# A change to a kernel

A Trainium2 kernel in raw Bass. Each change is traced through the code before it is run; then its result is given, and at the end why.

## The inputs

From the reference program:

~~~python
D_MODEL = 1024
BATCH = 1
SEQ = 512
DEPTH = 2
DEC_BATCH = 8
DEC_SEQ = 8
PAST_LEN = 4096
PAGE_SIZE = 128
EXPAND = 2
D_MIX = EXPAND * D_MODEL
D_SSD = D_MIX // 2
D_RET = D_MIX // 4
D_POOL = D_MIX // 4
SSD_HEAD_DIM = 64
SSD_HEADS = D_SSD // SSD_HEAD_DIM
SSD_GROUPS = 2
SSD_HPG = SSD_HEADS // SSD_GROUPS
SSD_STATE = 128
CONV_WIDTH = 4
CONV_DIM = D_SSD + 2 * SSD_GROUPS * SSD_STATE
SSD_CHUNK = 128
RET_HEADS = 8
RET_HEAD_DIM = D_RET // RET_HEADS
RET_CHUNK = 128
ROPE_BASE = 10000.0
POOL_WINDOWS = (2, 4, 8, 16)
POOL_GROUPS = len(POOL_WINDOWS)
POOL_GROUP_DIM = D_POOL // POOL_GROUPS
POOL_BUF = max(POOL_WINDOWS) - 1
EPS = 1e-6
IN_SIZES = (D_SSD, CONV_DIM, SSD_HEADS, D_RET, D_RET, D_RET, D_RET, D_POOL, D_POOL)
D_IN_PROJ = sum(IN_SIZES)
kernel_name = "hymba_style_ssd_retention_pool_decoder_step"
_drawn_inputs = setup_inputs
def setup_inputs(seed: int = 0) -> dict:
    key = jax.random.key(seed)
    ks = jax.random.split(key, 20)
    f32 = jnp.float32
    nrm = lambda k, s: jax.random.normal(k, s, f32)
    x_prompt = nrm(ks[0], (BATCH, SEQ, D_MODEL))
    x_sample = nrm(ks[1], (DEC_BATCH, DEC_SEQ, D_MODEL))
    state_ssm = 0.1 * nrm(ks[2], (DEPTH, DEC_BATCH, SSD_HEADS, SSD_HEAD_DIM, SSD_STATE))
    state_conv = nrm(ks[3], (DEPTH, DEC_BATCH, CONV_WIDTH - 1, CONV_DIM))
    state_ret = 0.1 * nrm(ks[4], (DEPTH, DEC_BATCH, RET_HEADS, RET_HEAD_DIM, RET_HEAD_DIM))
    state_pool = nrm(ks[5], (DEPTH, DEC_BATCH, POOL_BUF, D_POOL))
    norm_w = 1.0 + 0.02 * nrm(ks[6], (DEPTH, D_MODEL))
    w_in = nrm(ks[7], (DEPTH, D_MODEL, D_IN_PROJ)) * D_MODEL ** -0.5
    conv_w = nrm(ks[8], (DEPTH, CONV_WIDTH, CONV_DIM)) * CONV_WIDTH ** -0.5
    conv_b = 0.02 * nrm(ks[9], (DEPTH, CONV_DIM))
    dt0 = jnp.exp(jax.random.uniform(ks[10], (DEPTH, SSD_HEADS), f32, math.log(1e-3), math.log(1e-1)))
    dt_bias = dt0 + jnp.log(-jnp.expm1(-dt0))
    a_log = jnp.log(jax.random.uniform(ks[11], (DEPTH, SSD_HEADS), f32, 1.0, 16.0))
    d_skip = 1.0 + 0.1 * nrm(ks[12], (DEPTH, SSD_HEADS))
    ssd_norm_w = 1.0 + 0.02 * nrm(ks[13], (DEPTH, D_SSD))
    ret_norm_w = 1.0 + 0.02 * nrm(ks[14], (DEPTH, D_RET))
    pool_w = nrm(ks[15], (DEPTH, POOL_GROUPS, POOL_GROUP_DIM, POOL_GROUP_DIM)) * POOL_GROUP_DIM ** -0.5
    pool_scale = 1.0 + 0.1 * nrm(ks[16], (DEPTH, D_POOL))
    w_out = nrm(ks[17], (DEPTH, D_MIX, D_MODEL)) * D_MIX ** -0.5
    final_norm_w = 1.0 + 0.02 * nrm(ks[18], (D_MODEL,))
    return {"x_prompt": x_prompt, "x_sample": x_sample,
            "state_ssm": state_ssm, "state_conv": state_conv, "state_ret": state_ret, "state_pool": state_pool,
            "norm_w": norm_w, "w_in": w_in, "conv_w": conv_w, "conv_b": conv_b,
            "dt_bias": dt_bias, "a_log": a_log, "d_skip": d_skip,
            "ssd_norm_w": ssd_norm_w, "ret_norm_w": ret_norm_w,
            "pool_w": pool_w, "pool_scale": pool_scale, "w_out": w_out, "final_norm_w": final_norm_w}
def setup_inputs(seed=0):
    import zlib
    import numpy as np
    out = dict(_drawn_inputs(seed))
    spreads = {}
    factors = {'ssd_norm_w': 3.532, 'ret_norm_w': 22.563, 'final_norm_w': 8.461, 'pool_scale': 5.128}
    for name, (base, spread) in spreads.items():
        noise = np.random.default_rng([zlib.crc32(name.encode()), seed]).standard_normal(out[name].shape)
        drawn = base * np.exp(spread * noise) if base else spread * noise
        out[name] = __import__('jax').numpy.asarray(drawn.astype(out[name].dtype))
    for name, factor in factors.items():
        out[name] = (out[name] * factor).astype(out[name].dtype)
    return out
~~~

## The kernel

This version passes the check below. Parts that the changes do not touch are left out, as marked.

~~~python
# ... lines 1 to 4 stand in the diff
F32 = mybir.dt.float32
F32R = mybir.dt.float32r
ALU = mybir.AluOpType
ACT = mybir.ActivationFunctionType
P = 128
DEPTH = 2
D_MODEL = 1024
SEQ = 512
NB, NT = 8, 8
# ... lines 14 to 16 left out
KT = D_MODEL // P
HEADS = 16
HD = 64
PAIRS = HEADS // 2
GROUPS = 2
CH = 128
TILES = SEQ // CH + 1
# ... lines 24 to 26 left out
CONV_CHUNKS = 12
# ... lines 28 to 36 left out
U_GRET = U_POOL + 4
U_GPOOL = U_GRET + RP
U_Z = U_GPOOL + 4
# ... lines 40 to 47 left out
CONV_ORDER = (8, 9, 10, 11, 0, 1, 2, 3, 4, 5, 6, 7)
# ... lines 49 to 57 left out
S_RST = S_RET + 2 * TILES
S_SSD = S_RST + NB // 2
S_SST = S_SSD + 2 * TILES
S_GATE = S_SST + NB // 2
# ... lines 62 to 65 left out
POOL_SLOTS = (U_POOL, U_POOL + 1, S_SSD + 2, S_SSD + 4)
assert S_SST == U_GPOOL + 4 and S_RL + 1 < U_OUT and S_SST >= U_Z and S_GATE + PAIRS // 2 <= U_OUT
# ... lines 68 to 77 left out
    at, n = {}, 0
# ... lines 79 to 82 left out
        at[name] = (n, w)
# ... lines 84 to 88 left out
        self.eng, self.chain, self.of, self.n, self.last = eng, chain, of, 0, None
    def go(self, ins, signal=None, n=None, layer=None):
        if signal is None:
            self.n += 1
            signal, n = self.chain, self.n
        else:
            signal, n = self.of(signal, n, layer)
        ins.then_inc(signal, 1)
        self.last = (signal, n)
    def settle(self):
        if self.last is not None:
            self.eng.wait_ge(*self.last)
            self.last = None
# ... lines 102 to 105 left out
def trunk(nc: bass.Bass, a):
    with ExitStack() as ctx:
        top = [(nc.sbuf_base + 63) // 64 * 64]
        def place(name, shape, dt=F32, at=None):
            size = 4
            for d in shape[1:]:
                size *= d
            off = top[0] if at is None else at
            t = nc.alloc_sbuf_tensor_at(name, shape, dt, offset=off)
            if at is None:
                top[0] = off + (size + 31) // 32 * 32
                assert top[0] <= nc.sbuf_usable_end, (name, top[0] - nc.sbuf_usable_end)
            return t
        each = {}
        def sem(name, per_layer=0):
            s = ctx.enter_context(nc.semaphore(name))
            each[s.num] = per_layer
            return s
        def counted(now):
            def of(signal, n, layer=None):
                return signal, n + each[signal.num] * (now() if layer is None else layer)
# ... lines 127 to 130 left out
        w_lo = place("w_lo", [P, 2, KT, P], F32R)
        work = top[0]
        mix = place("mix", [P, 2, 2, 4, TOK], F32R)
# ... lines 134 to 139 stand in the diff
              for i, o in enumerate((2048, 3072, 4096, 5120, 0, 1024, 6144, 8192))]
        rw = work + 4 * 4608
        rs0 = place("ret0", [P, 2, STRIPS, RP, HD], at=work + 4 * 2048)
# ... lines 143 to 155 left out
        cvt_at = top[0]
        cvt = place("conv_out", [P, 2, PHALO])
        tmp = place("tmp", [P, 2, TOK])
# ... lines 159 to 164 stand in the diff
        hvec = place("head_vec", [HEADS, 2])
        pw = place("pool_w", [P, 4, P])
        cst = place("conv_state", [P, CONV_CHUNKS, NB, 3])
# ... lines 168 to 173 left out
        wdt_all = place("w_dt", [P, KT * DT_W + HEADS], at=tokv_at)
        wdt = wdt_all[:, 0:KT * DT_W].rearrange("p (k n) -> p k n", k=KT)
        fold = wdt_all[:, KT * DT_W:]
# ... lines 177 to 182 stand in the diff
        dt_raw, dt_e, dt_u, dt_l, dt_r, dt_s, dt_v, dt_w, reset = (xbc[0:HEADS, i, :] for i in range(9))
        cum = stk[0:HEADS, 0:TOK]
        ret_sq = (tmp[:, 0, :], tmp[:, 1, :], xbc[:, 8, :], xbc[:, 9, :])
        rstds = (rstd[:, :], ssq[:, :])
        sq_hi = [place(f"branch_square_high_{g}", [P, TOK], F32R, at=xbc_at + 4 * (TOK + SMP) * (8 + g))[:, :]
                 for g in range(GROUPS)]
        sq_lo = [place(f"branch_square_low_{g}", [P, TOK], F32R, at=(halo_at, cvt_at)[g])[:, :] for g in range(GROUPS)]
# ... lines 190 to 195 left out
        cpad = place("c_padded", [P, GROUPS, NB, 32], at=vtok_at)
        pad_eps = place("pad_eps", [P, 3])
        pad, eps = pad_eps[:, 0:2], pad_eps[:, 2:3]
        kwm = [place("k_to_end_seq_0", [P, RP * P], at=masked)[0:SMP, :],
# ... lines 200 to 204 left out
        mb = ctx.enter_context(nc.psum_tensor("misc", [P, 4, 512], F32))
# ... lines 206 to 213 left out
        def cols(t):
            return slice(t * CH, t * CH + (CH if t < TILES - 1 else SMP))
        def rows(t):
            return CH if t < TILES - 1 else SMP
        def cols_twice(t):
            return slice(t * CH, (t + 1) * CH)
        def strip(i):
            return slice(32 * i, 32 * (i + 1))
# ... lines 222 to 264 left out
        halo_used = sem("halo_used", 16)
        xbc_ok = sem("xbc_ready", CONV_CHUNKS)
        rot = sem("rotated", 2 * RP)
# ... lines 268 to 273 stand in the diff
        s_M = sem("ssd_weights", TILES)
        s_S = sem("ssd_state_sum", TILES - 1)
        s_Y = sem("ssd_y_sum", TILES)
        s_y = sem("ssd_y_read", TILES)
        s_h = sem("ssd_state", TILES - 1)
# ... lines 279 to 304 left out
        rp_out = sem("ret_state_stored", 32)
# ... lines 306 to 311 left out
        b_hi = sem("branch_squares_high", GROUPS)
        b_lo = sem("branch_squares_split", GROUPS)
        b_add = sem("branch_squares_added", PAIRS)
        b_sum = sem("branch_norm_sum", RP + GROUPS)
        b_rstd = sem("branch_rstd", RP + GROUPS)
        b_ln = sem("branch_norm_sum_read", RP + GROUPS)
# ... lines 318 to 339 left out
        chain_v, chain_a, chain_p = sem("vector_order"), sem("scalar_order"), sem("pool_order")
# ... lines 341 to 346 left out
        def _(sp):
# ... lines 348 to 351 left out
            def spread(t):
                done = cum_in[t % 2]
                if t >= 2:
                    sp.wait_ge(*of(s_Y, t - 1))
                if t < TILES - 1:
                    src = a["cum"][0:HEADS * SEQ].rearrange("(t n) -> t n", t=4)[t:t + 1, :]
                    sp.dma_start(decay[:, t % 2, :, :].rearrange("p h n -> p (h n)"),
                                 src.to_broadcast([P, HEADS * CH])).then_inc(done, 16)
                else:
                    src = a["cum"][HEADS * SEQ:].rearrange("(o h n) -> o h n", o=1, h=HEADS)
                    sp.dma_start(decay[:, t % 2, :, 0:SMP], src.to_broadcast([P, HEADS, SMP])).then_inc(done, 16)
# ... lines 363 to 365 left out
            def beside(l, s):
# ... lines 367 to 388 left out
                if s == S_RST - 1:
                    sp.wait_ge(*of(r_s, TILES - 1))
                    for e in range(2):
                        r = slice(e * HD, (e + 1) * HD)
                        sp.dma_start(a["ret_p"][l, r], rS[r, :, e * HD:(e + 1) * HD]).then_inc(rp_out, 16)
# ... lines 394 to 402 left out
                if S_SSD <= s < S_SST and (s - S_SSD) % 2 == 1:
# ... lines 404 to 406 left out
                    if t == TILES - 2:
                        sp.wait_ge(*of(s_h, TILES - 1))
                        sp.dma_start(a["ssm_p"][l], hT[:, :]).then_inc(hp_out, 16)
                        sp.wait_ge(*of(s_Y, TILES - 1))
                        load_four(l, 0)
                    if t == TILES - 1:
                        sp.wait_ge(*of(s_Y, TILES))
# ... lines 414 to 475 left out
        def _(pe):
# ... lines 477 to 510 left out
            def project_first():
                pe.wait_ge(*of(dt_w_ok, 1))
                dt_parts(0, 2)
                for step in range(KT + LAG):
# ... lines 515 to 519 left out
                    for u, k in ((1, step - LAG), (0, step)):
# ... lines 521 to 526 left out
                        elif k == (0 if u else KT // 2):
# ... lines 528 to 545 left out
            def project(u, between=None, at=KT - 1, then=None, then_at=KT):
                pe.wait_ge(*of(w_split, u + 1))
                o = u - U_OUT
                if u == 1:
                    pe.wait_ge(*of(x_new, 2 * OUT_CHUNKS, l - 1))
                elif o < 2:
                    pe.wait_ge(*of(evac, u - 1))
                else:
                    pe.wait_ge(*of(x_new, o - 1))
                for half in range(2):
                    for k in range(KT):
                        if half == 0 and u == EARLY:
                            pe.wait_ge(*of(h_lo, k + 1))
                        if half == 0 and o == 0:
                            pe.wait_ge(*of(mix_lo, k + 1))
                        if half == 0 and o == OUT_CHUNKS:
                            pe.wait_ge(*of(y_lo, k + 1))
                        mm = products(u, half, k)
                        if half * KT + k == at and between is not None:
                            between()
                        if half * KT + k == then_at and then is not None:
                            then()
                mm.then_inc(proj, 1)
# ... lines 569 to 584 left out
            def ssd_turn(t):
# ... lines 586 to 589 left out
                else:
                    pe.wait_ge(*of(s_h, t))
# ... lines 592 to 594 left out
                for g in range(GROUPS):
                    pe.matmul(mb[0:n, 2, g * P:g * P + n], xbc[:, 8 + g, cols(t)], xbc[:, 10 + g, cols(t)],
                              start=True, stop=True)
# ... lines 598 to 611 stand in the diff
                    pe.wait_ge(*of(s_ec, t))
                for j in range(PAIRS):
                    if t < TILES - 1:
# ... lines 615 to 617 left out
                    for e in range(2):
                        h = 2 * j + e
                        r = slice(e * HD, (e + 1) * HD)
                        mm = pe.matmul(dst[r, :], xdt[0:n, h * HD:(h + 1) * HD], decay[0:n, t % 2, h, 0:n],
                                       start=True, stop=not inter)
                        if inter:
                            mm = pe.matmul(dst[r, :], hT[:, h * HD:(h + 1) * HD], cdec_t[:, h, :],
                                           start=False, stop=True)
                mm.then_inc(s_Y, 1)
            def ssd_inter(q):
                if q == 0:
                    pe.wait_ge(*of(s_y, TILES))
                    pe.wait_ge(*of(s_bt, TILES))
# ... lines 631 to 633 left out
                for g in range(GROUPS):
# ... lines 635 to 643 left out
            def ssd_sums(q, g):
# ... lines 645 to 650 left out
                for i in range(STRIPS):
                    mm = pe.matmul(mb[:, i, :], bseq_[strip(i), q, g * P:(g + 1) * P],
                                   xdw[strip(i), g * 512:(g + 1) * 512], start=True, stop=True)
                mm.then_inc(hs_S, 1)
            def ret_turn(t):
# ... lines 656 to 663 left out
                for j in range(RP):
                    for e in range(2):
                        r = slice(e * HD, (e + 1) * HD)
# ... lines 667 to 673 left out
            def ret_y(t):
# ... lines 675 to 678 left out
                for j in range(RP):
                    dst = mb[:, 0, j * P:j * P + n]
                    halves_of = [(slice(e * HD, (e + 1) * HD), slice(j * P + e * HD, j * P + (e + 1) * HD))
# ... lines 682 to 690 left out
                if t < TILES - 1:
                    for j in range(RP):
                        for e in range(2):
                            r = slice(e * HD, (e + 1) * HD)
# ... lines 695 to 742 left out
            def pool_mm_(g):
                pe.wait_ge(*of(pooled_ok, g + 1))
                pe.wait_ge(*of(evac, U_GPOOL + g + 1))
                dst = acc_of(whole(l, U_GPOOL + g))
                for half in range(2):
                    mm = pe.matmul(dst[:, half, :], pw[:, g, :], halves(vT[:, g, :])[:, half, :],
                                   start=True, stop=True)
                mm.then_inc(pool_mm, 1)
# ... lines 751 to 777 left out
            for l in range(DEPTH):
# ... lines 779 to 782 left out
                for u in range(1, UNITS if l + 1 < DEPTH else UNITS - 2):
                    if U_GPOOL + 2 <= u < U_GPOOL + 6:
                        pe.wait_ge(*of(pool_out, u - U_GPOOL - 1))
                    if u == S_RST:
                        project(u, lambda: ret_inter(0), 2, lambda: ret_inter(1), KT + 1)
                    elif S_RST < u <= S_RST + 2:
                        project(u, lambda: ret_sums(u - S_RST - 1))
                    elif u == S_SST:
                        def beside():
                            pool_mm_(3)
                            ssd_inter(0)
                        project(u, beside)
                    elif u == S_SST + 1:
                        project(u, lambda: ssd_inter(1))
                        ssd_inter_turn()
                    elif u == S_SST + 2:
                        project(u, lambda: ssd_sums(0, 0))
                    elif u == S_SST + 3:
                        project(u, lambda: ssd_sums(0, 1), 2)
                        ssd_sums(1, 0)
                    elif u == S_SST + 4:
                        project(u, lambda: ssd_sums(1, 1), KT)
                    elif u == S_NORM + 3:
# ... lines 806 to 813 stand in the diff
                        dt_folded()
                    if U_GPOOL < u < U_GPOOL + 4 and (u - S_SSD) % 2 == 1:
                        pool_mm_(u - U_GPOOL - 1)
# ... lines 817 to 826 left out
                    if S_SSD <= u < S_SST:
                        t = (u - S_SSD) // 2
                        (ssd_turn if (u - S_SSD) % 2 == 0 else ssd_y)(t)
# ... lines 830 to 834 left out
        def _(eng):
# ... lines 836 to 839 left out
            def high(unit):
# ... lines 841 to 843 left out
                go(act(w_hi[:, unit % 2, :, :], w_raw[:, unit % RAW, :, :], ACT.Copy), w_hid, unit + 1, 0)
            def raw_high(j, at):
                go(act(raw_h(0, j), x[:, j, :], ACT.Copy, scale=vec[:, V_NW + j:V_NW + j + 1]), p_hi, j + 1, at)
            def split_y(j):
                eng.wait_ge(*of(y_full, j + 1))
                go(act(hin[:, 0, j, :], xbc[:, j, :], ACT.Copy), y_hi, j + 1)
            def half_high(u):
                for j in (2 * u, 2 * u + 1):
                    eng.wait_ge(*of(h_full, j + 1))
                    go(act(hin[:, 0, j, :], x[:, j, :], ACT.Copy), h_hi, j + 1)
# ... lines 854 to 862 left out
            def read_out(u):
                src = acc_of(whole(l, u))
                if u < U_CONV:
# ... lines 866 to 869 left out
                    go(act(halves(qk[:, i, :]), src, ACT.Copy, scale=1.0 if i < RP else HD ** -0.5), evac, u + 1)
                elif u < U_GRET:
# ... lines 872 to 875 left out
                    go(act(hb[:, w:w + HALF], src[:, 0, :], ACT.Copy))
                    go(act(hb[:, w + HALF:w + SEQ], src[:, 1, 0:SEQ - HALF], ACT.Copy))
                    go(act(hb[:, w + SEQ:].rearrange("p (b n) -> p b n", b=NB)[:, :, w:],
                           src[:, 1, SEQ - HALF:].rearrange("p (b n) -> p b n", b=NB), ACT.Copy), evac, u + 1)
                elif u < U_GPOOL:
                    go(act(halves(qk[:, RP + u - U_GRET, :]), src, ACT.Silu), evac, u + 1)
                elif u < U_Z:
                    i = u - U_GPOOL
# ... lines 884 to 893 left out
            def ssd_row_exps(t):
                m = decay[:, t % 2, :, :]
                eng.wait_ge(*of(cum_in[t % 2], 16 * (t // 2 + 1)))
                if t < TILES - 1:
                    if t == 1:
                        eng.wait_ge(*of(ret_free, 1))
                    else:
# ... lines 901 to 907 stand in the diff
                    go(act(els[:, :, :], ms[:, :, :, NT - 1], ACT.Exp), s_row, t)
                    eng.wait_ge(*of(ecs_in, 32))
                    go(act(ecs[:, :, :], ecs[:, :, :], ACT.Exp), ecs_ok, 1)
# ... lines 911 to 934 left out
            def ret_slot(t):
# ... lines 936 to 939 left out
                go(act(vtok[0:n, :], mb[0:n, 3, :], ACT.Copy), r_v, t + 1)
# ... lines 941 to 944 left out
            for j in range(KT):
                if j == 1:
                    eng.wait_ge(w0_in, 16)
                    go(act(w_hi[:, 0, 0:KT // 2, :], w_raw[:, 0, 0:KT // 2, :], ACT.Copy), w0_hi, 1)
                if j == 4:
                    eng.wait_ge(*of(s_raw[0], 16))
                    go(act(w_hi[:, 0, KT // 2:KT, :], w_raw[:, 0, KT // 2:KT, :], ACT.Copy), w_hid, 1, 0)
# ... lines 952 to 960 left out
            for l in range(DEPTH):
                for u in range(UNITS if l + 1 < DEPTH else UNITS - 2):
                    if u == S_SST + 1:
                        eng.wait_ge(*of(hs_I, 2))
                        go(act(itok[:, :], mb[:, 2:4, :].rearrange("p a n -> p (a n)"), ACT.Copy), hs_E, 1)
# ... lines 966 to 969 left out
                    if m >= 0:
# ... lines 971 to 978 left out
                        if l + 1 == DEPTH:
                            settle()
                            go(act(x[:, m, :], x[:, m, :], ACT.Copy, scale=T("fnw")[:, m:m + 1]))
# ... lines 982 to 987 left out
                    if u == 0:
                        eng.wait_ge(*of(dt_sum, 1))
                        go(act(halves(cvt[:, 0, 0:TOK]), mb[:, 0:2, 0:HALF], ACT.Copy), dt_part_ok, 1)
                    eng.wait_ge(*of(proj, u + 1))
                    even = S_SSD <= u < S_SST and (u - S_SSD) % 2 == 0
                    if even:
                        t = (u - S_SSD) // 2
                        if t > 0:
# ... lines 996 to 1003 stand in the diff
                        read_out(u)
                    if u < KT // 2:
                        half_high(u)
# ... lines 1007 to 1022 left out
                    if U_CONV < u <= U_POOL:
# ... lines 1024 to 1029 left out
                        go(act(xbc_two[:, k, SEQ:].rearrange("p (a b n) -> p a b n", a=2, b=NB),
                               sampled.unsqueeze(1).to_broadcast([P, 2, NB, NT]), ACT.Silu, bias=cb),
                           xbc_ok, i + 1)
                    if S_RET <= u < S_RST and (u - S_RET) % 2 == 0:
                        ret_slot((u - S_RET) // 2)
                    if S_RET <= u < S_RET + 4:
# ... lines 1036 to 1041 stand in the diff
                        ssd_clamp(t, 0, 2)
                    if u == S_RN:
                        eng.wait_ge(*of(rs_y, 1))
# ... lines 1045 to 1051 left out
                    if u == S_RL:
                        for i in range(RP):
                            eng.wait_ge(*of(ret_full, i + 1))
                            go(act(mix[:, 1, 0, i, :], qk[:, i, :], ACT.Copy), mix_hi, i + 1)
                    if S_NORM <= u < S_NORM + GROUPS:
# ... lines 1057 to 1065 left out
                        go(act(sq_hi[g], z_gate[g], ACT.Copy), b_hi, g + 1)
                    if u == S_NORM + GROUPS + 1:
                        eng.preload_act_table_set("natural_log_exp_and_others")
                        two_rstd(RP, PAIRS // GROUPS * P)
                    for j in Y_AT.get(u - S_NORM - GROUPS - 2, ()):
                        split_y(j)
            def square_half(m, half):
# ... lines 1073 to 1076 left out
                go(act(halves(x[:, m, :])[:, half, :], halves(x[:, m, :])[:, half, :], ACT.Copy,
# ... lines 1078 to 1093 left out
        def _(eng):
# ... lines 1095 to 1098 left out
            def split(unit):
                eng.wait_ge(*of(w_hid, unit + 1, 0))
                go(V.tensor_tensor(w_lo[:, unit % 2, :, :], w_raw[:, unit % RAW, :, :],
                                   w_hi[:, unit % 2, :, :].bitcast(F32), ALU.subtract), w_split, unit + 1, 0)
            def raw_low(j, at):
                eng.wait_ge(*of(p_hi, j + 1, at))
                go(V.scalar_tensor_tensor(out=raw_h(1, j), in0=x[:, j, :], scalar=v_(V_NW + j),
                                          in1=raw_h(0, j).bitcast(F32), op0=ALU.mult, op1=ALU.subtract), p_lo, j + 1, at)
            def add_square(j, at):
                eng.wait_ge(*of(sqd, j + 1, at))
                settle()
                if j == KT - 1:
                    go(V.tensor_tensor(ssq[:, :], ssq[:, :], tmp[:, j % 2, :], ALU.add), sq_all, at, 0)
                elif j == 0:
                    go(V.tensor_copy(ssq[:, :], tmp[:, j % 2, :]), sq_add, j + 1, at)
                else:
                    go(V.tensor_tensor(ssq[:, :], ssq[:, :], tmp[:, j % 2, :], ALU.add), sq_add, j + 1, at)
            def read_early(u):
# ... lines 1117 to 1121 left out
                go(V.tensor_tensor(halves(dst), src, halves(rstd[:, :]), ALU.mult), evac, u + 1)
# ... lines 1123 to 1147 left out
            def dt_part(k):
                if k == 0:
# ... lines 1150 to 1152 left out
                    go(V.scalar_tensor_tensor(out=dt_r, in0=dt_u, scalar=1.0, in1=dt_e, op0=ALU.subtract,
                                              op1=ALU.subtract))
                elif k == 2:
                    eng.wait_ge(*of(dt_s3, 1))
                    settle()
                    go(V.tensor_tensor(dt_r, dt_l, dt_r, ALU.subtract))
                    settle()
                    go(V.scalar_tensor_tensor(out=dt_r, in0=dt_raw, scalar=0.0, in1=dt_r, op0=ALU.max, op1=ALU.add))
                elif k == 3:
                    go(V.tensor_scalar(dt_v, dt_r, na[:, 0:1], -1.0, ALU.mult, ALU.mult))
                    go(V.tensor_copy(stk[32:32 + HEADS, 0:TOK], dt_r))
                    settle()
                    go(V.tensor_tensor_scan(cum, reset, dt_v, 0.0, ALU.mult, ALU.add))
                elif k == 4:
                    for q, (o, n, w) in enumerate(((0, TILES - 1, CH), (SEQ, NB, NT))):
                        cu = cum[:, o:o + n * w].rearrange("p (a b) -> p a b", a=n)
                        lastc = cu[:, :, w - 1:w].to_broadcast([HEADS, n, w])
                        i = V.tensor_tensor(dt_s[:, o:o + n * w].rearrange("p (a b) -> p a b", a=n), lastc, cu,
                                            ALU.subtract)
# ... lines 1172 to 1175 left out
                elif k == 6:
                    eng.wait_ge(*of(wl_ok, 1))
                    go(V.tensor_tensor(stk[64:64 + HEADS, 0:TOK], dt_w, dt_r, ALU.mult))
                    settle()
                    go(V.tensor_copy(gm[0:96, 0, :].rearrange("p (a n) -> p a n", a=2), stk[:, SEQ:].unsqueeze(1).to_broadcast([96, 2, SMP])), stk_ok, 1)
            def conv(i):
# ... lines 1182 to 1189 left out
                go(V.tensor_scalar(o, h[:, 3:3 + CVO], w[3], None, ALU.mult))
                for c in (2, 1, 0):
                    settle()
                    ins = V.scalar_tensor_tensor(out=o, in0=h[:, c:c + CVO], scalar=w[c], in1=o, op0=ALU.mult,
                                                 op1=ALU.add)
# ... lines 1195 to 1198 left out
            def rotate(i):
# ... lines 1200 to 1204 left out
                go(V.tensor_tensor(cvt[:, 1, 0:TOK], cvt[:, 0, 0:TOK], T("sin"), ALU.mult))
                go(V.tensor_tensor(q, q, T("cos"), ALU.mult))
                settle()
                go(V.tensor_tensor(q, q, cvt[:, 1, 0:TOK], ALU.add), rot, i + 1)
            def heads(ap, n=HEADS):
                return ap.rearrange("p (h d) -> p h d", h=n)
            def before(u):
                if U_GPOOL < u < U_GPOOL + 5:
                    pool_gate(u - U_GPOOL - 1)
# ... lines 1214 to 1218 left out
                if u == S_SST + 2:
                    ssd_decayed(4, 6)
                    ssd_add(0, 0)
                if u == S_SST + 3:
                    ssd_add(0, 1)
                if u == S_SST + 4:
                    ssd_add(1, 0)
                    ssd_add(1, 1)
            def ssd_1(t):
# ... lines 1228 to 1230 left out
                dt_b = tokv[:, t, 32:48].unsqueeze(2).to_broadcast([P, HEADS, HD])
                dw_b = tokv[:, t, 64:80].unsqueeze(2).to_broadcast([P, HEADS, HD])
                settle()
                go(V.tensor_tensor(heads(xdt[:, :]), src, dt_b, ALU.mult))
                go(V.tensor_tensor(heads(xdw[:, :]), src, dw_b, ALU.mult))
# ... lines 1236 to 1241 stand in the diff
                settle()
                for g in range(GROUPS):
                    m = decay[0:n, t % 2, 8 * g:8 * g + 8, 0:n]
                    ins = V.tensor_tensor(m, m, gm[0:n, g, 0:n].unsqueeze(1).to_broadcast([n, 8, n]), ALU.mult)
                    if g == 0:
# ... lines 1247 to 1249 left out
            def c_decay(t):
                eng.wait_ge(*of(s_row, t))
                settle()
                for g in range(GROUPS):
                    ins = V.tensor_tensor(cdec_t[:, 8 * g:8 * g + 8, :], cdec_t[:, 8 * g:8 * g + 8, :],
                                          xbc[:, 10 + g, cols(t)].unsqueeze(1).to_broadcast([P, 8, CH]), ALU.mult)
                    if g == 0:
# ... lines 1257 to 1280 stand in the diff
                    else:
                        src = mb[:, 2, j * SMP:(j + 1) * SMP]
                    y = xbc[:, j, cols(t)]
                    ins = V.scalar_tensor_tensor(out=y, in0=y, scalar=v_(V_DS + j), in1=src, op0=ALU.mult,
                                                 op1=ALU.add)
# ... lines 1286 to 1289 left out
            def ssd_b_seq():
                eng.wait_ge(*of(s_bt, TILES))
                settle()
                for q in range(2):
                    go(V.tensor_scalar(bseq_[:, q, :], btok[:, :, :].rearrange("p g n -> p (g n)"),
                                       T("bmask")[:, q:q + 1], None, ALU.mult), b_seq, q + 1)
            def ssd_decayed(first, end):
# ... lines 1297 to 1299 left out
                for n in range(first, end):
                    b = SEQ_OF[n]
                    go(V.tensor_tensor(heads(h0[n][:, :]), heads(h0[n][:, :]),
                                       els[:, :, b:b + 1].to_broadcast([P, HEADS, HD]), ALU.mult))
            def ssd_add(q, g):
                eng.wait_ge(*of(hs_S, 2 * q + g + 1))
                settle()
                c = slice(g * 512, (g + 1) * 512)
                for i in range(STRIPS):
                    h = h0[STRIPS * q + i]
                    ins = V.tensor_tensor(h[:, c], h[:, c], mb[:, i, :], ALU.add)
# ... lines 1311 to 1314 left out
            def ssd_sample_y():
# ... lines 1316 to 1318 left out
                for i in range(2):
                    at = slice(i * HD, (i + 1) * HD)
# ... lines 1321 to 1323 left out
                    go(V.tensor_tensor(e_i, e_i, turned, ALU.mult))
                settle()
                go(V.tensor_tensor(xbc[:, 0:8, SEQ:], xbc[:, 0:8, SEQ:], ecs[:, :, :], ALU.add), hs_y, 1)
            def ret_1(t):
# ... lines 1328 to 1335 left out
                go(V.tensor_tensor(pm, mb[0:n, 0:2, :].rearrange("p e (j n) -> p e j n", n=P)[:, :, :, 0:n],
                                   dm[0:n, :, :, 0:n], ALU.mult))
                if t == TILES - 1:
                    settle()
                    go(V.tensor_tensor(pm, pm, T("smask")[0:SMP, :].unsqueeze(1).unsqueeze(1).to_broadcast([n, 2, RP, n]),
                                       ALU.mult))
                go(V.tensor_tensor(heads(kw[0:n, :], RH), heads(mb[0:n, 2, :], RH),
                                   ed.unsqueeze(2).to_broadcast([n, RH, HD]), ALU.mult))
                settle()
                if t < TILES - 1:
                    go(V.tensor_tensor(qd[:, :, :], qk[:, 0:RP, cols(t)], T("inner").rearrange("p (j n) -> p j n", j=RP),
                                       ALU.mult), r_P, t + 1)
                else:
                    for j in range(RP):
                        ins = V.tensor_tensor(qd[:, j, 0:SMP].rearrange("p (b k) -> p b k", b=NB),
                                              qk[:, j, SEQ:].rearrange("p (b k) -> p b k", b=NB),
                                              T("inner")[:, j * CH:j * CH + NT].unsqueeze(1).to_broadcast([P, NB, NT]),
                                              ALU.mult)
# ... lines 1354 to 1357 left out
            def diag(ap, e):
                r = slice(e * HD, (e + 1) * HD)
# ... lines 1360 to 1396 left out
            def ret_decayed():
                for q in range(2):
                    st = rs0[:, q, :, :, :]
                    go(V.tensor_tensor(st, st, T("scdec").unsqueeze(1).unsqueeze(3).to_broadcast([P, STRIPS, RP, HD]),
                                       ALU.mult))
            def ret_add(q):
                eng.wait_ge(*of(rs_S, q + 1))
                settle()
                st = rs0[:, q, :, :, :].rearrange("p i j d -> p i (j d)")
# ... lines 1406 to 1437 left out
            def ret_out(i):
# ... lines 1439 to 1441 left out
                go(V.scalar_tensor_tensor(out=q, in0=q, scalar=v_(V_RN + i), in1=rstds[i % 2], op0=ALU.mult,
                                          op1=ALU.mult), b_used, i + 1)
                settle()
                go(V.tensor_tensor(q, q, qk[:, RP + i, :], ALU.mult), ret_full, i + 1)
            def mix_low(which, i):
                go(V.tensor_tensor(mix[:, which, 1, i, :], (vT, qk)[which][:, i, :],
                                   mix[:, which, 0, i, :].bitcast(F32), ALU.subtract), mix_lo, 4 * which + i + 1)
            def z_use(i):
                eng.wait_ge(*of(evac, U_Z + i + 1))
                settle()
                go(V.tensor_tensor(xbc[:, i, :], xbc[:, i, :], z_gate[i % 4], ALU.mult), g_z_used, i + 1)
# ... lines 1453 to 1458 left out
            for j in range(KT):
                if j == 1:
                    eng.wait_ge(w0_hi, 1)
                    go(V.tensor_tensor(w_lo[:, 0, 0:KT // 2, :], w_raw[:, 0, 0:KT // 2, :],
                                       w_hi[:, 0, 0:KT // 2, :].bitcast(F32), ALU.subtract), w0_lo, 1)
                if j == 4:
                    eng.wait_ge(*of(w_hid, 1, 0))
                    go(V.tensor_tensor(w_lo[:, 0, KT // 2:KT, :], w_raw[:, 0, KT // 2:KT, :],
                                       w_hi[:, 0, KT // 2:KT, :].bitcast(F32), ALU.subtract), w_split, 1, 0)
# ... lines 1468 to 1472 left out
            for l in range(DEPTH):
                for u in range(UNITS if l + 1 < DEPTH else UNITS - 2):
                    before(u)
                    even = S_SSD <= u < S_SST and (u - S_SSD) % 2 == 0
                    if even:
                        ssd_1((u - S_SSD) // 2)
# ... lines 1479 to 1482 left out
                    if o >= 0:
# ... lines 1484 to 1488 left out
                        go(V.tensor_tensor(halves(x[:, m, :]), halves(x[:, m, :]), acc_of(whole(l, u)), ALU.add),
# ... lines 1490 to 1520 left out
                        (ret_1 if (u - S_RET) % 2 == 0 else ret_2)(t)
                    if u == S_RST - 1:
                        ret_k_seq()
# ... lines 1524 to 1531 stand in the diff
                        pool(POOL_SLOTS.index(u))
                    if u == S_SST - 1:
                        ssd_b_seq()
                    if u == S_SST:
                        ssd_decayed(0, 4)
                    if u == S_SST + 1:
                        ssd_sample_y()
                    if u == S_SST + 2:
# ... lines 1540 to 1557 left out
                    if S_NORM <= u < S_NORM + GROUPS:
                        g = u - S_NORM
                        for j in range(4 * g, 4 * g + 4):
# ... lines 1561 to 1564 left out
                            else:
                                go(V.tensor_tensor(z_gate[g], z_gate[g], tmp[:, j % 2, :], ALU.add), b_add, j + 1)
# ... lines 1567 to 1570 left out
                        go(V.tensor_tensor(sq_lo[g], z_gate[g], sq_hi[g].bitcast(F32), ALU.subtract), b_lo, g + 1)
                    for j in Y_AT.get(u - S_NORM - GROUPS - 1, ()):
                        y = xbc[:, j, :]
                        eng.wait_ge(*of(b_rstd, RP + j // 4 + 1))
                        go(V.scalar_tensor_tensor(out=y, in0=y, scalar=v_(V_SN + j), in1=rstds[j // 4],
                                                  op0=ALU.mult, op1=ALU.mult), y_full, j + 1)
                    for j in Y_AT.get(u - S_NORM - GROUPS - 2, ()):
                        eng.wait_ge(*of(y_hi, j + 1))
                        go(V.tensor_tensor(hin[:, 1, j, :], xbc[:, j, :], hin[:, 0, j, :].bitcast(F32),
                                           ALU.subtract), y_lo, j + 1)
            def x_of(m, half):
# ... lines 1582 to 1585 left out
                go(V.tensor_tensor(xh, xh, acc_of(whole(DEPTH - 1, UNITS - KT + m))[:, half, :], ALU.add), x_half, n)
            def square_of(half):
                s_h = halves(ssq[:, :])[:, half, :]
                eng.wait_ge(sq_half, 2 * half + 1)
                settle()
                go(V.tensor_tensor(s_h, s_h, halves(tmp[:, KT % 2, :])[:, half, :], ALU.add), add_half, half + 1)
            def out_of(first, end, half):
# ... lines 1593 to 1595 left out
                r = halves(rstd[:, :])[:, half, :].unsqueeze(1).to_broadcast([P, 2, HALF])
                for i in range(first, end):
                    two = x[:, 2 * i:2 * i + 2, half * HALF:(half + 1) * HALF]
                    go(V.tensor_tensor(two, two, r, ALU.mult), f_ok, 4 * half + i + 1)
# ... lines 1600 to 1610 left out
        def _(eng):
# ... lines 1612 to 1615 left out
            def fill(i):
                conv_ = i < CONV_CHUNKS
                w, end = (3, HALO) if conv_ else (PB, PHALO)
                st = cst[:, CONV_ORDER[i], :, :] if conv_ else pst[:, i - CONV_CHUNKS, :, :]
# ... lines 1620 to 1789 left out
~~~

## The check

Each version is built for the chip and then run in the instruction-level simulator with its race detector on. The run must end, and the outputs must be finite and agree with the reference within bounds. A version can fail by a data race, a semaphore race, a deadlock, NaN or inf, wrong values, a read of memory that it has not written, or a refusal by the build. The simulator fills memory that was never written with NaN and refuses most reads of bytes that still belong to an earlier tile.

## Change 1, to the kernel above

~~~diff
--- before.py
+++ after.py
@@ -1,4 +1,5 @@
 from contextlib import ExitStack
+import functools
 import numpy as np
 import concourse.bass as bass
 from concourse import mybir
@@ -134,6 +135,7 @@
         decay = place("decay", [P, 2, HEADS, CH], at=work)
         cdec_t = place("c_decayed", [P, HEADS, CH], at=work + 4 * 4096)
         xdt = place("xdt", [P, HEADS * HD], at=work + 4 * 6144)
+        xdw_lo = place("xdt_to_end_low", [P, HEADS * HD], F32R, at=work + 4 * 7168)
         xdw = place("xdt_to_end", [P, HEADS * HD], at=work + 4 * 7168)
         hT = place("ssm_state", [P, HEADS * HD], at=work + 4 * 8192)
         h0 = [place(f"h0_{i}", [P, HEADS * HD], at=work + 4 * o)
@@ -159,6 +161,7 @@
         two_at = top[0]
         ssq = place("ssq", [P, TOK])
         rstd = place("rstd", [P, TOK])
+        xdw_hi = place("xdt_to_end_high", [P, HEADS * HD], F32R, at=two_at)
         itok = place("sample_inter_tok", [P, HEADS * HD], at=two_at)
         tab = place("tab", [P, TAB_N])
         vec = place("vec", [P, V_N])
@@ -177,6 +180,7 @@
         gm = place("scores", [P, GROUPS, CH])
         btok = place("b_tok", [P, GROUPS, P])
         masked = top[0]
+        btok_2 = place("b_tok_high_low", [P, 2, GROUPS * P], F32R, at=masked)
         bseq_ = place("b_tok_seq", [P, 2, GROUPS * P])
         el = place("exp_last", [P, HEADS])
         els = place("exp_last_sample", [P, HEADS, NB])
@@ -268,6 +272,9 @@
         sT = sem("ssd_turned", TILES)
         s_xdt = sem("ssd_xdt", TILES)
         s_bt = sem("ssd_b_tok", TILES)
+        s_elu = sem("ssd_decay_used", TILES - 2)
+        s_xhi = sem("ssd_to_end_high", TILES - 1)
+        s_xlo = sem("ssd_to_end_split", TILES - 1)
         s_exp = sem("ssd_exps", TILES)
         s_row = sem("ssd_row_exps", TILES - 1)
         s_ec = sem("ssd_c_decayed", TILES - 2)
@@ -598,14 +605,18 @@
                 for g in range(GROUPS):
                     mm = pe.transpose(mb[:, 3, g * P:(g + 1) * P], xbc_two[:, 8 + g, cols_twice(t)], ident)
                 mm.then_inc(sT, 1)
+            def ssd_states(t):
+                pe.wait_ge(*of(s_xlo, t + 1))
+                for g in range(GROUPS):
+                    b, c = slice(g * P, (g + 1) * P), slice(g * 512, (g + 1) * 512)
+                    pe.matmul(mb[:, g, :], btok_2[:, 0, b], xdw_hi[:, c], start=True, stop=False)
+                    pe.matmul(mb[:, g, :], btok_2[:, 0, b], xdw_lo[:, c], start=False, stop=False)
+                    mm = pe.matmul(mb[:, g, :], btok_2[:, 1, b], xdw_hi[:, c], start=False, stop=True)
+                mm.then_inc(s_S, 1)
             def ssd_y(t):
                 n = rows(t)
                 pe.wait_ge(*of(s_xdt, t + 1))
                 pe.wait_ge(*of(s_bt, t + 1))
-                if t < TILES - 1:
-                    for g in range(GROUPS):
-                        mm = pe.matmul(mb[:, g, :], btok[:, g, :], xdw[:, g * 512:(g + 1) * 512], start=True, stop=True)
-                    mm.then_inc(s_S, 1)
                 pe.wait_ge(*of(s_M, t + 1))
                 inter = 0 < t < TILES - 1
                 if inter:
@@ -806,8 +817,12 @@
                         project(u, lambda: (ssd_norm_sum(0), ssd_norm_sum(1)), 4)
                     elif u == S_RN + 2:
                         project(u, lambda: (ret_norm_sum(2), ret_norm_sum(3)), KT + KT // 2)
-                    elif U_GPOOL < u < U_GPOOL + 4 and (u - S_SSD) % 2 == 0:
-                        project(u, lambda: pool_mm_(u - U_GPOOL - 1))
+                    elif S_SSD < u < S_SST and (u - S_SSD) % 2 == 0:
+                        sums = functools.partial(ssd_states, (u - S_SSD) // 2 - 1)
+                        if U_GPOOL < u < U_GPOOL + 4:
+                            project(u, sums, 4, functools.partial(pool_mm_, u - U_GPOOL - 1), KT - 1)
+                        else:
+                            project(u, sums, 4)
                     elif u > 1 or l:
                         project(u)
                     if u == 2:
@@ -901,7 +916,7 @@
                         eng.wait_ge(*of(s_Y, t))
                     go(act(cdec_t[:, :, :], m, ACT.Exp))
                     if t > 1:
-                        eng.wait_ge(*of(s_h, t))
+                        eng.wait_ge(*of(s_elu, t - 1))
                     go(act(el[:, :], m[:, :, CH - 1], ACT.Exp), s_row, t)
                 else:
                     ms = m[:, :, 0:SMP].rearrange("p h (b k) -> p h b k", b=NB)
@@ -996,8 +1011,11 @@
                             ssd_clamp(t, 1, 2)
                             eng.wait_ge(*of(s_S, t))
                         eng.wait_ge(*of(sT, t + 1))
-                        go(act(btok[:, :, :], mb[:, 3, 0:256].rearrange("p (g n) -> p g n", g=2), ACT.Copy),
-                           s_bt, t + 1)
+                        if t < TILES - 1:
+                            go(act(btok_2[:, 0, :], mb[:, 3, 0:256], ACT.Copy), s_bt, t + 1)
+                        else:
+                            go(act(btok[:, :, :], mb[:, 3, 0:256].rearrange("p (g n) -> p g n", g=2), ACT.Copy),
+                               s_bt, t + 1)
                         if t > 0:
                             ssd_decay(t)
                     if EARLY <= u < U_OUT:
@@ -1036,6 +1054,9 @@
                         ssd_clamp(0, u - S_RET, 4)
                     if u == S_RET + 4:
                         ssd_decay(0)
+                    if even and t < TILES - 1:
+                        eng.wait_ge(*of(s_xdt, t + 1))
+                        go(act(xdw_hi[:, :], xdw[:, :], ACT.Copy), s_xhi, t + 1)
                     if S_SSD <= u < S_SST - 1 and not even:
                         t = (u - S_SSD) // 2 + 1
                         ssd_row_exps(t)
@@ -1236,6 +1257,12 @@
                 mask = (T("causal") if t < TILES - 1 else T("smask")[0:SMP, :])
                 go(V.tensor_tensor(gm[0:n, :, 0:n], mb[0:n, 2, 0:256].rearrange("p (g n) -> p g n", g=2)[:, :, 0:n],
                                    mask.unsqueeze(1).to_broadcast([n, GROUPS, n]), ALU.mult), s_xdt, t + 1)
+            def ssd_low(t):
+                eng.wait_ge(*of(s_bt, t + 1))
+                go(V.tensor_tensor(btok_2[:, 1, :], mb[:, 3, 0:256], btok_2[:, 0, :].bitcast(F32), ALU.subtract))
+                eng.wait_ge(*of(s_xhi, t + 1))
+                settle()
+                go(V.tensor_tensor(xdw_lo[:, :], xdw[:, :], xdw_hi[:, :].bitcast(F32), ALU.subtract), s_xlo, t + 1)
             def ssd_weights(t):
                 n = rows(t)
                 eng.wait_ge(*of(s_exp, t + 1))
@@ -1257,24 +1284,24 @@
                         go(ins)
                     else:
                         go(ins, s_ec, t)
+            def ssd_state(t):
+                eng.wait_ge(*of(s_S, t + 1))
+                st = mb[:, 0:2, :].rearrange("p a n -> p (a n)")
+                if t == 0:
+                    eng.wait_ge(*of(rp_out, 32))
+                settle()
+                if t == 0:
+                    go(V.tensor_copy(hT[:, :], st), s_h, 1)
+                else:
+                    go(V.tensor_tensor(hT[:, :], hT[:, :], st, ALU.add), s_h, t + 1)
             def ssd_2(t):
                 n = rows(t)
-                if t < TILES - 1:
-                    eng.wait_ge(*of(s_S, t + 1))
-                    st = mb[:, 0:2, :].rearrange("p a n -> p (a n)")
-                    if t == 0:
-                        eng.wait_ge(*of(rp_out, 32))
-                        settle()
-                        go(V.tensor_copy(hT[:, :], st), s_h, 1)
-                    else:
-                        eng.wait_ge(*of(s_Y, t + 1))
-                        settle()
-                        go(V.tensor_tensor(heads(hT[:, :]), heads(hT[:, :]),
-                                           el[:, :].unsqueeze(2).to_broadcast([P, HEADS, HD]), ALU.mult))
-                        settle()
-                        go(V.tensor_tensor(hT[:, :], hT[:, :], st, ALU.add), s_h, t + 1)
+                eng.wait_ge(*of(s_Y, t + 1))
+                if 0 < t < TILES - 1:
                     settle()
-                eng.wait_ge(*of(s_Y, t + 1))
+                    go(V.tensor_tensor(heads(hT[:, :]), heads(hT[:, :]),
+                                       el[:, :].unsqueeze(2).to_broadcast([P, HEADS, HD]), ALU.mult), s_elu, t)
+                settle()
                 for j in range(PAIRS):
                     if t < TILES - 1:
                         src = mb[:, 2 + j // 4, (j % 4) * P:(j % 4) * P + n]
@@ -1524,8 +1551,12 @@
                     if S_SSD <= u < S_SST:
                         t = (u - S_SSD) // 2
                         (ssd_weights if even else ssd_2)(t)
+                        if even and t < TILES - 1:
+                            ssd_low(t)
                         if (u - S_SSD) % 2 == 1 and t + 1 < TILES - 1:
                             c_decay(t + 1)
+                        if not even and t < TILES - 1:
+                            ssd_state(t)
                     if U_CONV <= u < U_POOL:
                         conv(u - U_CONV)
                     if u in POOL_SLOTS:
~~~

### Trace

1. Hunks in order.
 - `functools` is imported.
 - `xdw_lo` (F32R, 4096 B per partition) is placed at `work + 4 * 7168`, the bytes of `xdw`.
 - `xdw_hi` (4096 B) is placed at `two_at`, over `ssq`/`rstd`, where `itok` also lies.
 - `btok_2` (2 x 256 x 4 = 2048 B) is placed at `masked`, over the first `kwm` and `bseq_`.
 - New semaphores are `s_elu` (3), `s_xhi` (4) and `s_xlo` (4).
 - PE: the state product leaves `ssd_y` for `ssd_states`, three F32R products per group into misc banks 0 and 1, run inside the next even `project`. The pool product moves to the `then` slot.
 - ACT: the `el` wait changes from `s_h` to `s_elu`, `btok_2[:, 0]` replaces `btok` for t < 4, and there is an `xdw_hi` copy.
 - DVE: new `ssd_low` and `ssd_state`, a reordered `ssd_2`, and three call sites.

2. Trip counts, with TILES = 5 and S_SST = S_SSD + 10. `ssd_states` runs at u = S_SSD+2, +4, +6, +8, with t = 0, 1, 2, 3. `ssd_state(t)` runs on DVE at u = S_SSD+1, +3, +5, +7. `s_S`, `s_xhi`, `s_xlo` and `s_h` each reach 4 per layer. `s_elu` is raised for t = 1, 2, 3. The sums fit the declarations. `functools.partial` binds t at once, so no late closure arises.

3. Is `xdw` destroyed too early? `ssd_low` waits `s_xhi` t+1 before it writes `xdw_lo` over `xdw`, so the ACT read is finished. The subtraction is in place at equal addresses and dtype size, with no shifted overlap. `ssd_1(t+1)` rewrites the bytes after `ssd_state(t)` waited `s_S` t+1, so PE has read them. At t = 4 there is no split, and `ssd_sums` reads the plain `xdw`.

4. Aliases. 2 x TOK x 4 = 4608 B lie under the 4096 B of `xdw_hi`. Its ACT write follows `s_xdt`, which DVE raises after its early-unit reads of `rstd`. A rewrite at trip t follows ACT's wait on `s_S` t. `itok` is written at S_SST+1, after those reads. Where S_RN falls is left out. `btok_2` overlays `kwm`, last read by PE in `ret_sums` at S_RST+1 and S_RST+2 of the printed calls, and ACT's wait on `proj` for S_SSD lies behind that in PE order. `bseq_` comes at S_SST-1, after `ssd_state(3)` saw the last `s_S`.

5. Operands. In `ssd_states` both operands are F32R, 512 columns fit one 2 KiB bank, and start/stop cover one group per bank. `ssd_low` reads one PSUM tensor and one SBUF tensor, which the Trainium skill's PSUM page permits. The omitted low-by-low product is a small rounding term.

6. State arithmetic. `ssd_2(t)` waits `s_Y` t+1, then scales `hT` by `el` for t = 1..3. `ssd_state` settles, waits `s_S` and adds. ACT writes `el` for t = 2 after `s_elu` 1 and for t = 3 after `s_elu` 2, the previous readers. PE's `ssd_turn(t)` waits `s_h` t before it reuses the misc banks. Decay and sum have the right order.

7. Now the PSUM bank that `ssd_low` reads. `ssd_turn` transposes B into bank 3: `pe.transpose(mb[:, 3, g * P:(g + 1) * P], ...)`. Before the change its only reader was ACT, covered by `s_bt`. Now DVE reads it too: `go(V.tensor_tensor(btok_2[:, 1, :], mb[:, 3, 0:256], ...))`. Who overwrites bank 3 next? `ssd_2` reads y from `mb[:, 2 + j // 4, ...]`, so `ssd_y(t)` writes pairs 4 to 7 into bank 3, columns 0:512, both row halves. That covers the same columns 0:256.

8. What makes `ssd_y(t)` wait for that DVE read? Its waits are `s_xdt` t+1, `s_bt` t+1, `s_M` t+1 and, for 0 < t < 4, `s_ec` t. On DVE, `s_xdt` comes from `ssd_1`, and `s_M` comes from `ssd_weights(t)`. The loop calls `(ssd_weights if even else ssd_2)(t)` first and `ssd_low(t)` only after it. `s_ec` t is raised one odd trip earlier. So all of them can be met with the read of bank 3 still pending. `s_xlo` t+1 is waited on only in `ssd_states(t)`, inside `project(S_SSD+2t+2)`, after `ssd_y(t)` in PE order.

9. Could the intervening `project(S_SSD+2t+1)` supply the order? Take t = 0. It waits `evac` for a unit already read out by ACT, and `w_split` S_SSD+2, raised by DVE's `split(S_SSD+1)`. The call of `split` is left out. If it stands before `ssd_low(0)` in DVE order, it orders nothing about the bank 3 read. If the per-trip call stood in the later hidden lines of iteration u, it would follow `ssd_low` and close the question.

10. That later place can be tested with the odd trip. At u = S_SSD+1 DVE sits in `ssd_state(0)`, waiting for `s_S` 1. PE raises that inside `project(S_SSD+2)`, whose first line needs `split(S_SSD+2)`. If the split of u+1 stood after this point of iteration u, DVE would wait for PE and PE for DVE: a deadlock. So with one placement for all trips, the split must stand before, in hidden lines ahead of the `ssd_weights` call, and then step 9 gives no order. The call itself remains unseen.

11. Other links for t = 0: `pool_mm_(0)` first waits `pooled_ok` at S_SSD+7 on an odd unit, so it does not help here. ACT's `xdw_hi` copy signals only `s_xhi`, awaited by DVE alone. In time, `ssd_weights(0)` finishes its second multiply, raises `s_M`, and DVE then starts the 256-column read. If PE is held on `s_M`, it starts at once with pairs 0 to 3 in bank 2 and then enters bank 3. The PSUM page says that a TensorE write and a VectorE read on one bank and quadrant collide in hardware, and nothing printed keeps them apart.

12. SP side. At t = 3 SP waits `s_h` 4, which now needs `project(S_SSD+8)`. Its weight load must be issued before that wait. The load order and RAW are left out, so this stays a secondary hang risk.

13. Weighing. Steps 7 to 11 find a DVE read of bank 3 unordered against the `ssd_y(t)` write, met first at t = 0 of layer 0 and again for t = 1, 2 and 3. It rests on printed waits and on the split placement deduced in step 10. The hang of step 12 comes later and is only possible. The forecast is a data race report on misc bank 3.

Verdict before the run: it fails with a data race (chance of passing: 14 in 100).

### Result

The version failed with a data race.

~~~text
PsumBankConflict: PSUM bank conflict (core 0): PE WRITE(misc) and the earlier DVE READ(misc) both use PSUM bank 7, partitions 0-31, and nothing orders them: the earlier instruction is DVE instruction #230 and engine PE is only synchronized with DVE instructions through #229.
Prior Instruction I-9997 : DVE TensorTensor wait:S[ssd_b_tok]>=1 out=[dt.float32r@b_tok_high_low_97_set+256:[[512, 128], [1, 256]]] in=[dt.float32@misc_set+1536:[[2048, 128], [1, 256]], dt.float32@b_tok_high_low_97_set:[[512, 128], [1, 256]]] op=AluOpType.subtract  update:S[vector_order]++1
Current Instruction I-2353 :  PE Matmult out=[dt.float32@misc_set+1536:[[2048, 64], [1, 128]]] in=[dt.float32@decay_54_set+1024:[[4096, 128], [1, 128]], dt.float32@xdt_56_set+512:[[1024, 128], [1, 64]]] start_tensor_calc=True stop_tensor_calc=True tile_size=(128, 64) tile_position=(0, 0) 
~~~

## Trying a fix

Steps 7 and 8 found this: DVE #230 is the `btok_2[:, 1, :]` subtraction of `ssd_low(0)`, and PE, synchronized only through #229, writes misc bank 3 (PSUM bank 7). The read must precede `s_M`, already awaited by PE; moving it needs no semaphore.

~~~diff
--- before.py
+++ after.py
@@ -1259,6 +1259,4 @@
                                    mask.unsqueeze(1).to_broadcast([n, GROUPS, n]), ALU.mult), s_xdt, t + 1)
             def ssd_low(t):
-                eng.wait_ge(*of(s_bt, t + 1))
-                go(V.tensor_tensor(btok_2[:, 1, :], mb[:, 3, 0:256], btok_2[:, 0, :].bitcast(F32), ALU.subtract))
                 eng.wait_ge(*of(s_xhi, t + 1))
                 settle()
@@ -1266,4 +1264,7 @@
             def ssd_weights(t):
                 n = rows(t)
+                if t < TILES - 1:
+                    eng.wait_ge(*of(s_bt, t + 1))
+                    go(V.tensor_tensor(btok_2[:, 1, :], mb[:, 3, 0:256], btok_2[:, 0, :].bitcast(F32), ALU.subtract))
                 eng.wait_ge(*of(s_exp, t + 1))
                 settle()
~~~

The `settle()` in `ssd_weights` now waits for the bank 3 read before the multiplies that raise `s_M`, so `ssd_y(t)` cannot enter bank 3 early for t = 0 to 3. ACT raises `s_bt` without needing `s_M`, so no wait cycle appears, and no count or space changes. The remaining risks are a hang through SP's wait on `s_h` 4 and a hidden user of the bytes under `xdw_hi`. A pass is likelier than not. Chance of passing: 77 in 100.

The patched version passed the check.

The run confirms that the bank 3 read now precedes `ssd_y(t)` and that the version ends with agreeing outputs; it was not run on a chip. The patch cures the fault. The subtraction now stands ahead of the weight multiplies, which `settle()` holds back until it has completed. That `ssd_weights` raises `s_M` after them rests on left-out lines, which the pass supports. The printed lines show no second place to mend.

## Why change 1 failed

The deciding rule comes from the message and from the Trainium skill's PSUM page: two engines on one bank and quadrant need an order. The page says a collision raises an error and returns wrong data to the reader. On hardware the same could happen whenever the two accesses overlap.

Before the change ACT's copy was the reader of B in bank 3, and it raised `s_bt` itself, which `ssd_y(t)` awaits.

The trace in hindsight. Steps 7 and 8 decided it. One count is false and does not bear on the verdict: step 1 gives DVE three call sites, but the diff adds two, `ssd_low(t)` and `ssd_state(t)`. Step 6 also names the waits of `ssd_state` in the wrong order: the code waits for `s_S` first and settles after it, which leaves the state arithmetic as the step describes it.

Steps 9 and 10 rested on the unseen call of `split`. The message confirms their conclusion for t = 0, since no such link ordered PE behind the read. The recurrence at t = 1 to 3 is not shown by the run, though the same lines serve those trips. The hang doubt of step 12 is settled by the patched version, which keeps those SP waits and the moved product and ends.

To carry over. When a change gives a PSUM bank a second reading engine, check that some wait of the bank's next user on another engine is ordered after that new read completes. A signal raised by an earlier instruction of the reading engine's queue does not give that order.
